# A change to a kernel

A Trainium2 kernel in Tile. Each change is traced through the code before it is run; then its result is given, and at the end why.

## The reference

~~~python
import jax, jax.numpy as jnp
from jax import lax
import numpy as np
D_MODEL = 1024
BATCH = 1
SEQ = 1024
DEPTH = 1
HEAD_DIM = 64
DIL_PAIRS = ((128, 1), (512, 4), (2048, 16))
N_DIL_GROUPS = len(DIL_PAIRS)
HEADS_PER_DIL_GROUP = 4
N_DIL_HEADS = N_DIL_GROUPS * HEADS_PER_DIL_GROUP
DIL_WIDTH = N_DIL_HEADS * HEAD_DIM
DIL_OUT_WIDTH = HEADS_PER_DIL_GROUP * HEAD_DIM
N_FOX_HEADS = 8
FOX_WIDTH = N_FOX_HEADS * HEAD_DIM
FOX_BLOCK = 128
N_BRANCHES = 2
D_FF = -(-8 * D_MODEL // (3 * 256)) * 256
RMS_EPS = 1e-6
NEG_INF = -1e30
ATTN_SCALE = HEAD_DIM ** -0.5
IN_COLS = 3 * DIL_WIDTH + 3 * FOX_WIDTH + N_FOX_HEADS + N_BRANCHES * D_MODEL
kernel_name = 'hybrid_dilated_fox_gated_block'
def rms_norm(x, g):
    xf = x.astype(jnp.float32)
    y = xf * lax.rsqrt(jnp.mean(xf * xf, axis=-1, keepdims=True) + RMS_EPS)
    return (y * g.astype(jnp.float32)).astype(x.dtype)
def alibi_slopes(n):
    return 2.0 ** (-8.0 * jnp.arange(1, n + 1, dtype=jnp.float32) / n)
def dilated_window_attention(q, k, v, window, dilation, slopes):
    b, s, h, dh = q.shape
    w = window // dilation
    span = w * dilation
    s_pad = -(-s // span) * span
    nb = s_pad // span
    pad = ((0, 0), (0, s_pad - s), (0, 0), (0, 0))
    def to_blocks(t):
        return jnp.pad(t, pad).reshape(b, nb, w, dilation, h, dh)
    def with_prev(t):
        prev = jnp.pad(t, ((0, 0), (1, 0), (0, 0), (0, 0), (0, 0), (0, 0)))[:, :-1]
        return jnp.concatenate([prev, t], axis=2)
    qb = to_blocks(q)
    kw = with_prev(to_blocks(k))
    vw = with_prev(to_blocks(v))
    scores = jnp.einsum('bnqrhd,bnkrhd->bnrhqk', qb, kw,
                        preferred_element_type=jnp.float32) * ATTN_SCALE
    qi = jnp.arange(w)[:, None]
    ki = jnp.arange(2 * w)[None, :] - w
    rel = qi - ki
    glob = jnp.arange(nb)[:, None] * w + ki
    valid = ((rel >= 0) & (rel <= w))[None] & (glob >= 0)[:, None, :]
    bias = -slopes[:, None, None] * (rel * dilation).astype(jnp.float32)[None]
    logits = jnp.where(valid[None, :, None, None], scores + bias[None, None, None], NEG_INF)
    m = jnp.max(logits, axis=-1, keepdims=True)
    p = jnp.exp(logits - m)
    denom = jnp.sum(p, axis=-1, keepdims=True)
    lse = (m + jnp.log(denom))[..., 0]
    o = jnp.einsum('bnrhqk,bnkrhd->bnqrhd', (p / denom).astype(v.dtype), vw,
                   preferred_element_type=jnp.float32)
    out = o.reshape(b, s_pad, h, dh)[:, :s]
    lse = lse.transpose(0, 1, 4, 2, 3).reshape(b, s_pad, h)[:, :s]
    return out, lse
def forgetting_attention(q, k, v, log_f):
    b, s, h, dh = q.shape
    c = jnp.cumsum(log_f, axis=1)
    s_pad = -(-s // FOX_BLOCK) * FOX_BLOCK
    nblk = s_pad // FOX_BLOCK
    qb = jnp.pad(q, ((0, 0), (0, s_pad - s), (0, 0), (0, 0)))
    qb = qb.reshape(b, nblk, FOX_BLOCK, h, dh).transpose(1, 0, 2, 3, 4)
    cqb = jnp.pad(c, ((0, 0), (0, s_pad - s), (0, 0)))
    cqb = cqb.reshape(b, nblk, FOX_BLOCK, h).transpose(1, 0, 3, 2)
    ck = c.transpose(0, 2, 1)
    starts = jnp.arange(nblk) * FOX_BLOCK
    kpos = jnp.arange(s)
    def block(args):
        q_blk, c_blk, start = args
        sc = jnp.einsum('bqhd,bkhd->bhqk', q_blk, k,
                        preferred_element_type=jnp.float32) * ATTN_SCALE
        decay = c_blk[..., None] - ck[:, :, None, :]
        qpos = start + jnp.arange(FOX_BLOCK)
        mask = kpos[None, :] <= qpos[:, None]
        p = jax.nn.softmax(jnp.where(mask, sc + decay, NEG_INF), axis=-1)
        return jnp.einsum('bhqk,bkhd->bqhd', p.astype(v.dtype), v,
                          preferred_element_type=jnp.float32)
    out = lax.map(block, (qb, cqb, starts))
    return out.transpose(1, 0, 2, 3, 4).reshape(b, s_pad, h, dh)[:, :s]
def setup_inputs(seed: int = 0) -> dict:
    key = jax.random.key(seed)
    ks = jax.random.split(key, 13)
    f32 = jnp.float32
    def dense(k, shape, fan_in, gain=1.0):
        return jax.random.normal(k, shape, f32) * (gain * fan_in ** -0.5)
    return {
        'x': jax.random.normal(ks[0], (BATCH, SEQ, D_MODEL), f32),
        'norm_mix_g': 1.0 + 0.01 * jax.random.normal(ks[1], (DEPTH, D_MODEL), f32),
        'w_in': dense(ks[2], (DEPTH, D_MODEL, IN_COLS), D_MODEL),
        'b_fgt': jax.random.uniform(ks[3], (DEPTH, N_FOX_HEADS), f32, 1.0, 4.0),
        'b_gate': 0.01 * jax.random.normal(ks[4], (DEPTH, N_BRANCHES * D_MODEL), f32),
        'w_dil_out': dense(ks[5], (DEPTH, DIL_OUT_WIDTH, D_MODEL), DIL_OUT_WIDTH),
        'w_fox_out': dense(ks[6], (DEPTH, FOX_WIDTH, D_MODEL), FOX_WIDTH),
        'w_out': dense(ks[7], (DEPTH, D_MODEL, D_MODEL), D_MODEL),
        'norm_ffn_g': 1.0 + 0.01 * jax.random.normal(ks[8], (DEPTH, D_MODEL), f32),
        'w_ffn_in': dense(ks[9], (DEPTH, D_MODEL, 2 * D_FF), D_MODEL),
        'w_ffn_down': dense(ks[10], (DEPTH, D_FF, D_MODEL), D_FF),
        'norm_final_g': 1.0 + 0.01 * jax.random.normal(ks[11], (D_MODEL,), f32),
    }
def reference(x, norm_mix_g, w_in, b_fgt, b_gate, w_dil_out, w_fox_out, w_out,
              norm_ffn_g, w_ffn_in, w_ffn_down, norm_final_g):
    b, s, _ = x.shape
    slopes = alibi_slopes(N_DIL_HEADS).reshape(N_DIL_GROUPS, HEADS_PER_DIL_GROUP)
    o1 = DIL_WIDTH
    o2 = 3 * DIL_WIDTH
    o3 = o2 + 3 * FOX_WIDTH
    o4 = o3 + N_FOX_HEADS
    for layer in range(DEPTH):
        h = rms_norm(x, norm_mix_g[layer])
        proj = h @ w_in[layer]
        dil = proj[..., :o2].reshape(b, s, 3, N_DIL_GROUPS, HEADS_PER_DIL_GROUP, HEAD_DIM)
        fox = proj[..., o2:o3].reshape(b, s, 3, N_FOX_HEADS, HEAD_DIM)
        f_logit = proj[..., o3:o4].astype(jnp.float32) + b_fgt[layer]
        gates = jax.nn.sigmoid(proj[..., o4:].astype(jnp.float32) + b_gate[layer])
        g_a, g_b = gates[..., :D_MODEL], gates[..., D_MODEL:]
        outs, lses = [], []
        for g, (window, dilation) in enumerate(DIL_PAIRS):
            o_g, lse_g = dilated_window_attention(dil[:, :, 0, g], dil[:, :, 1, g],
                                                  dil[:, :, 2, g], window, dilation, slopes[g])
            outs.append(o_g)
            lses.append(lse_g)
        alpha = jax.nn.softmax(jnp.stack(lses, axis=0), axis=0)
        o_a = jnp.sum(alpha[..., None] * jnp.stack(outs, axis=0), axis=0)
        y_a = o_a.reshape(b, s, DIL_OUT_WIDTH).astype(x.dtype) @ w_dil_out[layer]
        o_b = forgetting_attention(fox[:, :, 0], fox[:, :, 1], fox[:, :, 2],
                                   jax.nn.log_sigmoid(f_logit))
        y_b = o_b.reshape(b, s, FOX_WIDTH).astype(x.dtype) @ w_fox_out[layer]
        merged = (g_a * y_a + g_b * y_b).astype(x.dtype)
        x = x + merged @ w_out[layer]
        h2 = rms_norm(x, norm_ffn_g[layer])
        gu = h2 @ w_ffn_in[layer]
        x = x + (jax.nn.silu(gu[..., :D_FF]) * gu[..., D_FF:]) @ w_ffn_down[layer]
    return rms_norm(x, norm_final_g)
_drawn_inputs = setup_inputs
def setup_inputs(seed=0):
    import zlib
    import numpy as np
    out = dict(_drawn_inputs(seed))
    spreads = {}
    factors = {'norm_mix_g': 8.0, 'b_gate': 30.178, 'norm_ffn_g': 34.111, 'norm_final_g': 31.996}
    for name, (base, spread) in spreads.items():
        noise = np.random.default_rng([zlib.crc32(name.encode()), seed]).standard_normal(out[name].shape)
        drawn = base * np.exp(spread * noise) if base else spread * noise
        out[name] = __import__('jax').numpy.asarray(drawn.astype(out[name].dtype))
    for name, factor in factors.items():
        out[name] = (out[name] * factor).astype(out[name].dtype)
    return out
~~~

## The kernel

This version passes the check below. Parts that the changes do not touch are left out, as marked.

~~~python
from contextlib import ExitStack
import concourse.bass as bass
import concourse.tile as tile
from concourse import bass_isa, mybir
from concourse.masks import make_identity
from concourse._compat import with_exitstack
F32 = mybir.dt.float32
F32R = mybir.dt.float32r
I32 = mybir.dt.int32
AF = mybir.ActivationFunctionType
ALU = mybir.AluOpType
PSUM = bass.MemoryType.PSUM
P = 128
D = 1024
S = 1024
KT = D // P
NT = S // P
HALF = 512
DH = 64
SCALE = DH ** -0.5
EPS = 1e-6
DIL_W = 768
FOX_W = 512
# ... lines 24 to 26 left out
DFF = 2816
NFF = DFF // P
NEG = -1e30
BIG = 1e33
SLOPES = [2.0 ** (-8.0 * k / 12.0) for k in range(1, 13)]
class Pair:
    def __init__(self, hi, lo):
        self.hi, self.lo = hi, lo
    def __getitem__(self, idx):
        return Pair(self.hi[idx], self.lo[idx])
# ... lines 37 to 53 left out
):
# ... lines 55 to 57 left out
    def pool_of(name, bufs, side="left"):
        return tc.tile_pool(name=name, bufs=bufs, side=side, reuse_waits="tile")
    wpool = ctx.enter_context(tc.tile_pool(name="wpool", bufs=2))
    cpool = ctx.enter_context(tc.tile_pool(name="cpool", bufs=1))
    small = ctx.enter_context(tc.tile_pool(name="small", bufs=4))
    right = ctx.enter_context(tc.tile_pool(name="right", bufs=1, side="right")).tile([P, 88], F32, name="right")
# ... lines 64 to 66 left out
    psd = ctx.enter_context(tc.tile_pool(name="psd", bufs=6, space=PSUM))
    psf = ctx.enter_context(tc.tile_pool(name="psf", bufs=2, space=PSUM))
    dpool = ctx.enter_context(tc.tile_pool(name="dpool", bufs=1, space=bass.MemoryType.DRAM))
    o_dram = dpool.tile([6, P, S], F32, name="o_dram")
    uid = [0]
    def nm(s):
        uid[0] += 1
        return f"{s}_{uid[0]}"
    def pd():
        return psd.tile([P, HALF], F32, tag="d", name=nm("pd"))
    def split(hi, lo, src):
        nc.scalar.activation(out=hi, in_=src, func=AF.Copy)
        return nc.vector.tensor_tensor(out=lo, in0=src, in1=hi.bitcast(F32), op=ALU.subtract)
    def mm3(psum, w, m, start, stop):
        nc.tensor.matmul(psum, w.hi, m.hi, start=start, stop=False)
        nc.tensor.matmul(psum, w.hi, m.lo, start=False, stop=False)
        last_mm[0] = nc.tensor.matmul(psum, w.lo, m.hi, start=False, stop=stop)
    last_mm = [None]
    last_w = [None]
    def load_w(src, kt, n, tag="w", bufs=2, pool=None, chunk=None, rpool=None, rbufs=2, shared=0, between=None):
        pool = pool or wpool
        row = -(-n // P) * P
        hi = pool.tile([P, kt, row], F32R, tag=tag + "h", name=nm("wh"), bufs=bufs)
        lo = pool.tile([P, kt, row], F32R, tag=tag + "l", name=nm("wl"), bufs=bufs)
        chunk = chunk or n
        for c0 in range(0, n, chunk):
            cs = slice(c0, min(n, c0 + chunk))
            own = rpool and c0 >= shared
            raw = (rpool if own else wpool).tile([P, kt, cs.stop - c0], F32, tag="wr", name=nm("wr"),
# ... lines 96 to 102 left out
    ident = cpool.tile([P, P], F32, name="ident")
    make_identity(nc, ident[:])
    ones = cpool.tile([P, P], F32, name="ones")
    epst = cpool.tile([P, 1], F32, name="epst")
    nc.gpsimd.memset(epst[:], EPS)
    def load_gain(pool, g):
        t = pool.tile([P, D], F32, tag="gain", name=nm("gain"), bufs=1)
        nc.scalar.dma_start(out=t[:], in_=g.broadcast_to([P, D]))
        return t
    def rstd(ss, by_sqrt):
        def tiny(n):
            return small.tile([P, 1], F32, tag=n, name=nm(n))
# ... lines 115 to 130 left out
    def norm_transpose(xt, gain, hT, col, pool, by_sqrt, bufs=2):
        hn = pool.tile([P, D], F32, tag="hn", name=nm("hn"), bufs=bufs)
        ss = small.tile([P, 1], F32, tag="ss", name=nm("ss"))
# ... lines 134 to 137 left out
        for k0 in range(0, KT, 4):
            pt = psf.tile([P, HALF], F32, tag="f", name=nm("pt"))
# ... lines 140 to 142 left out
            p4 = pt[:].rearrange("p (k t) -> p k t", k=4)
            split(hT.hi[:, k0:k0 + 4, col:col + P], hT.lo[:, k0:k0 + 4, col:col + P], p4)
    def projT1(w, h2, evac, hh):
        pt = pd()
        for k in range(KT):
            mm3(pt[:], w[:, k], h2[hh][:, k], k == 0, k == KT - 1)
        evac(hh, pt)
    def projT(w, h2, evac, kt=KT):
        pt = [pd(), pd()]
        for k in range(kt):
            for hh in range(2):
                m = h2[hh][:, k]
                nc.tensor.matmul(pt[hh][:], w.hi[:, k], m.hi, start=(k == 0), stop=False)
                nc.tensor.matmul(pt[hh][:], w.hi[:, k], m.lo, start=False, stop=False)
            for hh in range(2):
                m = h2[hh][:, k]
                nc.tensor.matmul(pt[hh][:], w.lo[:, k], m.hi, start=False, stop=(k == kt - 1))
        for hh in range(2):
            evac(hh, pt[hh])
    hT_t = hpool.tile([P, 2, KT, S], F32R, name="hT_t")
    hT_all = Pair(hT_t[:, 0], hT_t[:, 1])
    hT = [hT_all[:, :, hh * HALF:(hh + 1) * HALF] for hh in range(2)]
    g_dram = dpool.tile([2 * KT, P, S], F32, name="g_dram")
    fqk_dram = dpool.tile([2, 4, 2, P, S], F32, name="fqk_dram")
    vf_dram = dpool.tile([NT, P, FOX_W], F32, name="vf_dram")
    dqk_dram = dpool.tile([2, 3, 2, P, S], F32, name="dqk_dram")
    vd_dram = dpool.tile([3, NT, P, 256], F32, name="vd_dram")
    STR = ((1, 4, 8), (1, 8, 8))
    def view(t, r):
        return t.rearrange("p (i r) -> p r i", r=r)
    def ahead(pool, c0, dst, dl=1, sc=1.0):
        pf = [psf.tile([P, HALF], F32, tag="f", name=nm("pf")) for _ in range(2)]
        w = load_w(w_in[:, c0:c0 + P], KT, P)
        for hh in range(2):
            for k in range(KT):
                mm3(pf[hh][:], w[:, k], hT[hh][:, k], k == 0, k == KT - 1)
        n = HALF // dl
        st = pool.tile([P, dl, S // dl], F32, tag="fst", name=nm("fst"), bufs=2)
        for hh in range(2):
            nc.scalar.activation(out=st[:, :, hh * n:(hh + 1) * n], in_=view(pf[hh][:], dl), func=AF.Copy, scale=sc)
        nc.scalar.dma_start(out=dst, in_=st[:].rearrange("p r i -> p (r i)"))
    def dil_cols(u, g, a):
        return a * DIL_W + g * 256 + u * P
    TWOS = [[(0, g, a) for g in range(2)] for a in range(2)]
    BESIDE = [(0, 2, 0), (0, 2, 1)] + [(1, g, a) for g in range(3) for a in range(2)]
    B11, B21 = hT[0][:, :4], hT[0][:, 4:]
    B12, B22 = hT[1][:, :4], hT[1][:, 4:]
    def raw_w(src):
        t = wpool.tile([P, KT, P], F32, tag="wr", name=nm("wr"), bufs=2)
        nc.sync.dma_start(out=t[:], in_=src.rearrange("(k p) c -> p k c", p=P))
        return t
    def pair_of(raw):
        w = Pair(*[wpool.tile([P, KT, P], F32R, tag="w" + n, name=nm("w" + n), bufs=2) for n in "hl"])
        split(w.hi[:], w.lo[:], raw)
        return w
    def left_side(pool, rg, ru, bufs):
        def pair(k, tag, bufs):
            return Pair(*[pool.tile([P, k, P], F32R, tag=tag + n, name=nm("w" + n), bufs=bufs) for n in "hl"])
        def fill(w, raw):
            split(w.hi[:], w.lo[:], raw)
            return w
        g1, g2, u1, u2 = rg[:, :4], rg[:, 4:], ru[:, :4], ru[:, 4:]
        S34, A22, A1 = pair(KT, "s34", 1), pair(4, "a22", bufs), pair_of(rg[:])
        s12 = pool.tile([P, KT, P], F32, tag="s", name=nm("s12"), bufs=2)
# ... lines 207 to 209 left out
        s34 = pool.tile([P, KT, P], F32, tag="s", name=nm("s34"), bufs=2)
        nc.gpsimd.tensor_tensor(out=s34[:, :4], in0=g1, in1=u1, op=ALU.subtract)
        nc.gpsimd.tensor_tensor(out=s34[:, 4:], in0=g2, in1=s12[:, 4:], op=ALU.subtract)
        return A1, S12, fill(S34, s34[:]), fill(A22, u2)
    def prod(bank, a, b, first=False):
        for k in range(4):
            w, m = a[:, k], b[:, k]
            for n, (p, q) in enumerate(((w.hi, m.hi), (w.hi, m.lo), (w.lo, m.hi))):
                last_mm[0] = nc.tensor.matmul(bank[:], p, q, start=first and k == 0 and n == 0,
                                              stop=k == 3 and n == 2, skip_group_check=True)
    def projections(pool, T, c, dst, dls, sc, hl=False):
        T1, T2, T3, T4 = T
        o1, o2 = [pool.tile([P, dl, S // dl], F32, tag="qo", name=nm("qo"), bufs=3) for dl in dls]
        n1, n2 = [HALF // dl for dl in dls]
        cc, v2, v3 = [pool.tile([P, HALF], F32, tag=n, name=nm(n), bufs=1) for n in ("cc", "v2", "v3")]
        A1, S12, S34, A22 = left_side(pool, *[raw_w(w_in[:, c0:c0 + P]) for c0 in c], 1)
        b1, b2, b3 = pd(), pd(), pd()
        def copy(out, bank, r=1):
            nc.scalar.activation(out=out, in_=view(bank[:], r), func=AF.Copy, scale=sc)
        def join(out, bank, other, r=1):
            p, q = view(bank[:], r), view(other[:], r)
            if sc == 1.0:
                nc.vector.tensor_tensor(out=out, in0=p, in1=q, op=ALU.add)
            else:
                nc.vector.scalar_tensor_tensor(out=out, in0=p, scalar=sc, in1=q, op0=ALU.mult, op1=ALU.add)
# ... lines 235 to 249 left out
        for o, d in zip((o2, o1), dst[::-1]):
            flat = o[:].rearrange("p r i -> p (r i)")
            if hl:
                hi = pool.tile([P, S], F32R, tag="qh", name=nm("qh"), bufs=1)
# ... lines 254 to 258 left out
    LAG = 3
# ... lines 260 to 263 left out
    def finish(pool, po, den, o):
        dn = pool.tile([P, HALF], F32, tag="den", name=nm("den"), bufs=1)
        rn = pool.tile([P, HALF], F32, tag="rc", name=nm("rc"), bufs=1)
        nc.scalar.activation(out=rn[:], in_=den[:], func=AF.Ln)
        nc.scalar.activation(out=rn[:], in_=rn[:], func=AF.Exp, scale=-1.0)
        nc.vector.tensor_tensor(out=dn[:], in0=den[:], in1=rn[:], op=ALU.mult)
        nc.vector.scalar_tensor_tensor(out=dn[:], in0=dn[:], scalar=2.0, in1=rn[:],
                                       op0=ALU.subtract, op1=ALU.mult)
        nc.vector.scalar_tensor_tensor(out=o, in0=po[:], scalar=-1.0, in1=dn[:],
                                       op0=ALU.mult, op1=ALU.mult)
    def turns(ops):
        done = []
        for two in zip(*ops[::-1]):
            for o, a, b in two:
                def mm():
                    return nc.tensor.matmul(o, a, b, start=True, stop=True)
                if len(done) < 2:
                    done.append(mm())
                else:
                    with tc.issue_after(done[0].ins), tc.issue_after(done[1].ins):
                        mm()
    lf = cpool.tile([P, NT, 8], F32, name="lf")
    negc = cpool.tile([P, NT, 8], F32, name="negc")
    w0_ctx = pool_of("w0", 1, side="right")
    w0pool = w0_ctx.__enter__()
    def load_wv(w, cols):
        for c0, n, at in cols:
            raw = wpool.tile([P, KT, n], F32, tag="wr" if n == P else "wf", name=nm("wr"), bufs=2 if n == P else 1)
            nc.sync.dma_start(out=raw[:], in_=w_in[:, c0:c0 + n].rearrange("(k p) c -> p k c", p=P))
            last = split(w.hi[:, :, at:at + n], w.lo[:, :, at:at + n], raw[:])
        return last
    with pool_of("foxv", 2) as vpool:
        xts = []
        def load_x():
            i = len(xts)
            if i < NT:
                xts.append(vpool.tile([P, D], F32, tag="xt", name=nm("xt"), bufs=4))
                nc.sync.dma_start(out=xts[i][:], in_=x[i * P:(i + 1) * P, :])
# ... lines 302 to 304 left out
        bg = cpool.tile([P, 16], F32, name="bg")
        bf = cpool.tile([P, 8], F32, name="bf")
# ... lines 307 to 312 left out
        def values(i):
            hh, c = divmod(i * P, HALF)
            st = vpool.tile([P, FOX_W], F32, tag="vst", name=nm("vst"), bufs=2)
            n = 256 if i < 2 else FOX_W
            for c0 in range(0, FOX_W, n):
                pv = pd()
                for k in range(KT):
                    mm3(pv[:, :n], hT[hh][:, k, c:c + P], wv[:, k, c0:c0 + n], k == 0, k == KT - 1)
                nc.vector.tensor_copy(st[:, c0:c0 + n], pv[:, :n])
            nc.gpsimd.dma_start(out=vf_dram[i], in_=st[:])
        for i in range(NT):
# ... lines 324 to 326 left out
            if i == NT - 3:
                w0 = Pair(*[w0pool.tile([P, KT, 264], F32R, name=nm("w0"), bufs=1) for _ in range(2)])
# ... lines 329 to 332 left out
    with pool_of("comb1", 1) as tpool:
        hl = tpool.tile([P, 2, 4, 4, HALF], F32R, name="tT1")
        T1, T2, T3, T4 = T = [Pair(hl[:, 0, i], hl[:, 1, i]) for i in range(4)]
        def form(k0):
            ks = slice(k0, k0 + 2)
            f1, f2, f3, f4 = [wpool.tile([P, 2, HALF], F32, tag=t, name=nm("f"), bufs=2)
                              for t in ("wh", "wh", "wl", "wl")]
            def vec(out, p, q, op=ALU.subtract):
                nc.vector.tensor_tensor(out=out[:], in0=p[:], in1=q[:], op=op)
            def back(out, b):
                vec(out, b.hi[:, ks].bitcast(F32), b.lo[:, ks].bitcast(F32), ALU.add)
            def keep(t, f):
                split(t.hi[:, ks], t.lo[:, ks], f[:])
# ... lines 346 to 357 left out
        with pool_of("dilv", 1) as vpool:
            sts = [vpool.tile([P, 512], F32, name=nm("vst"), bufs=1) for _ in range(2)]
            w12 = Pair(*[vpool.tile([P, KT, 512], F32R, name=nm("wv"), bufs=1) for _ in range(2)])
# ... lines 361 to 408 left out
        with pool_of("proj", 1) as upool:
            cums = [upool.tile([P] + d, F32, name=n, bufs=1) for n, d in (
                ("sums", [2, P]), ("az", [NT * 8]), ("u", [NT * 8]), ("t1", [NT * 8]), ("tot", [NT, 8]))]
            for pr in range(0, 4, 2):
                for a in range(2):
                    c0 = FOX0 + a * FOX_W + pr * P
                    projections(upool, T, (c0, c0 + P), [fqk_dram[a, pr + i] for i in range(2)], (1, 1),
                                (SCALE, 1.0)[a], True)
                if pr == 0:
                    decay(*cums)
            for two in TWOS:
                projections(upool, T, [dil_cols(*t) for t in two], [dqk_dram[t] for t in two],
                            [STR[a][g] for u, g, a in two], (SCALE, 1.0)[two[0][2]])
    f_ctx = pool_of("beside", 1)
    fpool = f_ctx.__enter__()
    R0 = fpool.tile([P, 256], F32, name="R0", bufs=1)
    R1 = fpool.tile([P, 2, 256], F32, name="R1", bufs=1)
    R2 = fpool.tile([P, P], F32, name="R2", bufs=1)
    with pool_of("dilm", 1) as mpool:
        ri = mpool.tile([P, 256], I32, name="ri", bufs=1)
        nc.gpsimd.iota(out=ri[:], pattern=[[1, 256]], base=0, channel_multiplier=-1)
        nc.vector.tensor_copy(R0[:], ri[:])
        nc.vector.tensor_scalar(out=R2[:], in0=R0[:, :P], scalar1=8.0, scalar2=None, op0=ALU.mult)
        nc.gpsimd.affine_select(out=R0[:], in_=R0[:], compare_op=ALU.is_ge, fill=BIG, base=0,
                                pattern=[[1, 256]], channel_multiplier=-1)
# ... lines 434 to 437 left out
        odd = mpool.tile([P, P], I32, name="odd", bufs=1)
        oddf = mpool.tile([P, P], F32, name="oddf", bufs=1)
        nc.vector.tensor_scalar(out=odd[:], in0=ri[:, :P], scalar1=1, scalar2=None, op0=ALU.bitwise_and)
        nc.vector.tensor_copy(oddf[:], odd[:])
        nc.vector.scalar_tensor_tensor(out=R2[:], in0=oddf[:], scalar=BIG, in1=R2[:],
                                       op0=ALU.mult, op1=ALU.add)
        r1 = mpool.tile([P, 2, 256], I32, name="r1", bufs=1)
        nc.gpsimd.iota(out=r1[:], pattern=[[-1, 2], [1, 256]], base=0, channel_multiplier=-2)
        nc.vector.tensor_copy(R1[:], r1[:])
        nc.gpsimd.affine_select(out=R1[:], in_=R1[:], compare_op=ALU.is_ge, fill=BIG, base=0,
                                pattern=[[-1, 2], [1, 256]], channel_multiplier=-2)
        nc.gpsimd.affine_select(out=R1[:], in_=R1[:], compare_op=ALU.is_ge, fill=BIG, base=P,
                                pattern=[[1, 2], [-1, 256]], channel_multiplier=2)
    with pool_of("fox", 1) as spool:
        vf = spool.tile([P, NT, 4, 2, DH], F32, name="vf", bufs=1)
        nc.gpsimd.dma_start(out=vf[:].rearrange("p t a b d -> p t (a b d)"), in_=vf_dram.rearrange("t p c -> p t c"))
        def fox_qk(pool, ql, pr):
            qx = [pool.tile([P, S], F32R, tag=f"qx{e}", name=nm("qx"), bufs=1) for e in range(2)]
            kx = [pool.tile([P, S], F32R, tag=f"kx{e}", name=nm("kx"), bufs=1) for e in range(2)]
            for e in range(2):
                q, k = [fqk_dram[a, pr, :, half[e], :] for a in range(2)]
                for to, src in ((kx, k), (qx, (q[0], q[0]))):
                    for i in range(2):
                        nc.scalar.dma_start(out=to[e][half[i], :].bitcast(F32), in_=src[i])
                nc.scalar.dma_start(out=ql[e][:DH, :].bitcast(F32), in_=q[1])
            return qx, ql, kx
        def fox_scores(pool, qk, h, b):
            qx, ql, kx = qk
            e = h % 2
            nj = 4 * b + 4
            width = [HALF - P * max(0, j - 4 * b) for j in range(nj)]
            off = [sum(width[:j]) for j in range(nj + 1)]
            L = pool.tile([P, off[nj]], F32, tag=f"L{b}", name=nm("L"), bufs=2)
            Mx = pool.tile([P, HALF], F32, tag="Mx", name=nm("Mx"), bufs=4)
            for j in range(nj):
                n = max(width[j], 256)
                qs = slice((b + 1) * HALF - n, (b + 1) * HALF)
                pt = pd()
                kj = kx[e][:, j * P:(j + 1) * P]
                nc.tensor.matmul(pt[:, HALF - n:], kj, qx[e][:, qs], start=True, stop=False)
                nc.tensor.matmul(pt[:, HALF - n:], kj, ql[e][:, qs], start=False, stop=True)
                Lj = L[:, off[j]:off[j + 1]]
                c0 = HALF - width[j]
                nc.scalar.activation(out=Lj, in_=pt[:, c0:], func=AF.Identity,
                                     bias=negc[:, j, h:h + 1])
                if j >= 4 * b:
                    nc.gpsimd.affine_select(out=Lj[:, :P], in_=Lj[:, :P], compare_op=ALU.is_ge,
                                            fill=NEG, base=0, pattern=[[1, P]], channel_multiplier=-1)
                if j == 0:
                    if b == 0:
                        nc.vector.tensor_copy(Mx[:, :P], Lj[:, :P])
                else:
                    prev = L[:, c0:HALF] if j == 1 else Mx[:, c0:]
                    nc.vector.tensor_tensor(out=Mx[:, c0:], in0=prev, in1=Lj, op=ALU.max)
            nc.gpsimd.partition_all_reduce(Mx[:], Mx[:], P, bass_isa.ReduceOp.max)
            return L, Mx, width, off
        def fox_exp(sc, b):
            L, Mx, width, off = sc
            nj = 4 * b + 4
            runs = [(j, j + 2) for j in range(0, 4 * b, 2)] + [(j, j + 1) for j in range(4 * b, nj)]
            for j0, j1 in runs:
# ... lines 499 to 501 left out
                if n == 1:
                    nc.vector.tensor_tensor(out=Lr, in0=Lr, in1=Mx[:, c0:], op=ALU.subtract)
                else:
                    L3 = Lr.rearrange("p (a c) -> p a c", a=n)
                    nc.vector.tensor_tensor(out=L3, in0=L3,
                                            in1=Mx[:].unsqueeze(1).broadcast_to([P, n, HALF]),
                                            op=ALU.subtract)
                nc.scalar.activation(out=Lr, in_=Lr, func=AF.Exp)
            for j in range(1, nj):
                c0 = HALF - width[j]
                if j == 1 and c0:
                    nc.vector.tensor_copy(Mx[:, :c0], L[:, :c0])
                prev = L[:, c0:HALF] if j == 1 else Mx[:, c0:]
                nc.vector.tensor_tensor(out=Mx[:, c0:], in0=prev, in1=L[:, off[j]:off[j + 1]], op=ALU.add)
        def fox_values(pool, scs, pr, b):
            nj = 4 * b + 4
            for sc in scs:
                fox_exp(sc, b)
            po, den = pd(), pd()
            for j in range(nj - 1, -1, -1):
                for e in (1, 0):
                    L, _, width, off = scs[e]
                    nc.tensor.matmul(po[half[e], HALF - width[j]:], vf[:, j, pr, e], L[:, off[j]:off[j + 1]],
                                     start=(j == nj - 1), stop=(j == 0), skip_group_check=True)
            for e in (1, 0):
                nc.tensor.matmul(den[half[e], :], ones[:, :64], scs[e][1][:], start=True, stop=True)
            o = pool.tile([P, HALF], F32, tag="o", name=nm("o"), bufs=2)
            finish(pool, po, den, o[:])
            nc.gpsimd.dma_start(out=o_dram[2 + pr, :, b * HALF:(b + 1) * HALF], in_=o[:])
        with pool_of("foxa", 2) as apool:
            pend = None
            ql = [apool.tile([P, S], F32R, name=f"ql{e}", bufs=1) for e in range(2)]
            for e in range(2):
                nc.gpsimd.memset(ql[e][DH:, :].bitcast(F32), 0.0)
            for pr in range(4):
                qk = fox_qk(apool, ql, pr)
                for b in range(2):
                    unit = [fox_scores(apool, qk, 2 * pr + e, b) for e in range(2)], pr, b
                    if pend:
                        fox_values(apool, *pend)
                    pend = unit
            fox_values(apool, *pend)
    for u, g, a in BESIDE:
        ahead(fpool, dil_cols(u, g, a), dqk_dram[u, g, a], STR[a][g], (SCALE, 1.0)[a])
    with pool_of("dil", 1) as spool:
        vd, last_pv = [None, None, None], [None]
        def load_vd(pool, g):
            vd[g] = pool.tile([P, NT, 2, 2, DH], F32, tag=f"vd{g}", name=nm("vd"), bufs=1)
            nc.gpsimd.dma_start(out=vd[g][:].rearrange("p t a b d -> p t (a b d)"),
                                in_=vd_dram[g].rearrange("t p c -> p t c"))
        load_vd(spool, 0)
        load_vd(spool, 1)
        def dil_qk(pool, u):
            qk = [[None, None] for _ in range(3)]
            for g in range(3):
                for a in range(2):
                    qk[g][a] = pool.tile([P, STR[a][g], S // STR[a][g]], F32, tag=f"qk{g}{a}", name=nm("dqk"), bufs=1)
                    nc.scalar.dma_start(out=qk[g][a][:].rearrange("p r i -> p (r i)"), in_=dqk_dram[u, g, a])
            return qk
        def dil_scores(pool, qk, u, b):
            L0, L2, Mx, L1 = [[pool.tile([P] + d, F32, tag=n, name=nm(n), bufs=bufs) for e in range(2)]
                              for n, d, bufs in (("L0", [NT, P], 3), ("L2", [4, P], 3),
                                                 ("Mx", [HALF], 4), ("L1", [2, 2, 256], 3))]
            def rows(g, a, e):
                return qk[g][a][half[e]]
            for jj in range(2):
                pts = [pd(), pd()]
                ms = [P if j < NT - 1 else 64 for j in range(4 * jj, 4 * jj + 4)]
                turns([[(pts[e][:, i * P:i * P + m], rows(0, 1, e)[:, 0, j * P:(j + 1) * P],
                         rows(0, 0, e)[:, 0, j * P + b:j * P + 2 * m:2])
                        for i, (j, m) in enumerate(zip(range(4 * jj, NT), ms))] for e in range(2)])
                for e in range(2):
                    for a, m, w in ((0, 4, P),) if jj == 0 else ((0, 3, P), (3, 1, 64)):
                        nc.vector.scalar_tensor_tensor(
                            out=L0[e][:, 4 * jj + a:4 * jj + a + m, :w], scalar=-SLOPES[2 * u + e],
                            in0=R0[:, b:2 * w:2].unsqueeze(1).broadcast_to([P, m, w]),
                            in1=pts[e][:, a * P:a * P + m * w].rearrange("p (a c) -> p a c", a=m),
                            op0=ALU.mult, op1=ALU.add)
            pts = [pd(), pd()]
            turns([[(pts[e][:, i * P:(i + 1) * P], rows(2, 1, e)[:, b + 2 * i], rows(2, 0, e)[:, b + 2 * i])
                    for i in range(4)] for e in range(2)])
            for e in range(2):
                nc.vector.scalar_tensor_tensor(
                    out=L2[e][:], in0=R2[:].unsqueeze(1).broadcast_to([P, 4, P]), scalar=-SLOPES[8 + 2 * u + e],
                    in1=pts[e][:].rearrange("p (a c) -> p a c", a=4), op0=ALU.mult, op1=ALU.add)
            for r2 in range(2):
                r = b + 2 * r2
                pts = [pd(), pd()]
                turns([[(pts[e][:, kb * 256:kb * 256 + 256], rows(1, 1, e)[:, r + 4 * kb], rows(1, 0, e)[:, r])
                        for kb in range(2)] for e in range(2)])
                for e in range(2):
                    nc.vector.scalar_tensor_tensor(
                        out=L1[e][:, r2], in0=R1[:], scalar=-4.0 * SLOPES[4 + 2 * u + e],
                        in1=pts[e][:].rearrange("p (k i) -> p k i", k=2), op0=ALU.mult, op1=ALU.add)
            scs = list(zip(L0, L1, L2, Mx))
            for sc in scs:
                over_keys(sc, ALU.max)
                nc.gpsimd.partition_all_reduce(sc[3][:], sc[3][:], P, bass_isa.ReduceOp.max)
            return scs
        def by_query(Mx):
            return (Mx[:].rearrange("p (a c) -> p a c", a=NT), Mx[:].rearrange("p (i r) -> p r i", r=2),
                    Mx[:].rearrange("p (m c) -> p c m", c=4))
        def over_keys(sc, op):
            L0, L1, L2, Mx = sc
            M0, M1, M2 = by_query(Mx)
            nc.vector.tensor_copy(M0[:, 0], L0[:, 0, :64])
            nc.vector.tensor_tensor(out=M0[:, 1:], in0=L0[:, 1:, :64], in1=L0[:, :NT - 1, 64:], op=op)
            nc.vector.tensor_tensor(out=M2, in0=M2, in1=L2[:], op=op)
            for kb in range(2):
                nc.vector.tensor_tensor(out=M1, in0=M1, in1=L1[:, :, kb], op=op)
        def dil_exp(sc):
            L0, L1, L2, Mx = sc
            M0, M1, M2 = by_query(Mx)
            nc.vector.tensor_tensor(out=L0[:, :, :64], in0=L0[:, :, :64], in1=M0, op=ALU.subtract)
            nc.vector.tensor_tensor(out=L0[:, :NT - 1, 64:], in0=L0[:, :NT - 1, 64:], in1=M0[:, 1:],
                                    op=ALU.subtract)
            nc.scalar.activation(out=L0[:, :NT - 1], in_=L0[:, :NT - 1], func=AF.Exp)
            nc.scalar.activation(out=L0[:, NT - 1, :64], in_=L0[:, NT - 1, :64], func=AF.Exp)
            nc.vector.tensor_tensor(out=L2[:], in0=L2[:], in1=M2, op=ALU.subtract)
            nc.scalar.activation(out=L2[:], in_=L2[:], func=AF.Exp)
            for kb in range(2):
                nc.vector.tensor_tensor(out=L1[:, :, kb], in0=L1[:, :, kb], in1=M1, op=ALU.subtract)
            nc.scalar.activation(out=L1[:], in_=L1[:], func=AF.Exp)
            over_keys(sc, ALU.add)
        def dil_values(pool, scs, u, b, o):
            for sc in scs:
                dil_exp(sc)
            po, den = pd(), pd()
            todo = []
            for e in (1, 0):
                L0, L1, L2, _ = scs[e]
                p0, p1, p2 = po[half[e], :], *[po[half[e], :].rearrange(*v, **n) for *v, n in (
                    ("p (i r) -> p r i", dict(r=2)), ("p (m c) -> p c m", dict(c=4)))]
                one = [(p1[:, r2], 1, b + 2 * r2 + 4 * kb, L1[:, r2, kb]) for r2 in range(2) for kb in range(2)]
                one += [(p2[:, c2], 2, b + 2 * c2, L2[:, c2]) for c2 in range(4)]
                for j in range(NT):
                    m = P if j < NT - 1 else 64
                    one.append((p0[:, j * 64:j * 64 + m], 0, j, L0[:, j, :m]))
                todo.append(one)
            n = len(todo[0])
            for i in range(n):
                for e, one in zip((1, 0), todo):
                    dst, g, tt, src = one[i]
                    last_pv[0] = nc.tensor.matmul(dst, vd[g][:, tt, u, e], src, start=(i == 0), stop=(i == n - 1),
                                                  skip_group_check=True)
            for e in (1, 0):
                nc.tensor.matmul(den[half[e], :], ones[:, :64], scs[e][3][:], start=True, stop=True)
            finish(pool, po, den, o[:, b::2])
            if b == 1:
                nc.gpsimd.dma_start(out=o_dram[u], in_=o[:])
        with pool_of("dila", 1) as apool:
            pend = None
            for u in range(2):
                qk = dil_qk(apool, u)
                for b in range(2):
                    scs = dil_scores(apool, qk, u, b)
                    if b == 0:
                        o = apool.tile([P, S], F32, tag="o", name=nm("o"), bufs=1)
                    if not pend:
                        load_vd(apool, 2)
                    unit = scs, u, b, o
                    if pend:
                        dil_values(apool, *pend)
                    pend = unit
            dil_values(apool, *pend)
    for i, (br, dt) in enumerate(merge_order):
        n = br * KT + dt
        with tc.issue_after(last_pv[0].ins) if i == 2 * KT - 1 else ExitStack():
            ahead(fpool, GATE0 + n * P, g_dram[n])
    f_ctx.__exit__(None, None, None)
    with pool_of("gates", 2) as mpool:
        def land():
            return mpool.tile([P, S], F32, tag="land", name=nm("land"), bufs=4)
        ohl = {}
        def load_o(br, c0, n):
            o = Pair(mpool.tile([P, n, S], F32R, name=nm("oh"), bufs=1),
                     mpool.tile([P, n, S], F32R, name=nm("ol"), bufs=1))
            for c in range(n):
                raw = land()
                nc.gpsimd.dma_start(out=raw[:], in_=o_dram[c0 + c])
                split(o.hi[:, c], o.lo[:, c], raw[:])
            ohl[br] = o
        def merge(br, dt):
            gt = land()
            nc.sync.dma_start(out=gt[:], in_=g_dram[br * KT + dt])
            nc.scalar.activation(out=gt[:], in_=gt[:], func=AF.Sigmoid,
                                 bias=bg[:, br * 8 + dt:br * 8 + dt + 1])
            if br == 1:
                ms[dt] = mpool.tile([P, S], F32, tag="m", name=nm("m"), bufs=LAG + 2)
            def evac(hh, pt):
                hs = slice(hh * HALF, (hh + 1) * HALF)
                m, g = ms[dt][:, hs], gt[:, hs]
                if br == 1:
                    nc.vector.tensor_tensor(out=m, in0=pt[:], in1=g, op=ALU.mult)
                else:
                    nc.vector.tensor_tensor(out=g, in0=pt[:], in1=g, op=ALU.mult)
                    nc.vector.tensor_tensor(out=m, in0=m, in1=g, op=ALU.add)
                    split(hT[hh].hi[:, dt], hT[hh].lo[:, dt], m)
            wsrc, kt = ((w_dil_out, 2), (w_fox_out, 4))[br]
            w = load_w(wsrc[:, dt * P:(dt + 1) * P], kt, P)
            projT(w, [ohl[br][:, :, hh * HALF:(hh + 1) * HALF] for hh in range(2)], evac, kt)
        load_o(1, 2, 4)
        ms = {}
        for n, (br, dt) in enumerate(merge_order):
            merge(br, dt)
            if n == 0:
                load_o(0, 0, 2)
    x1_dram = dpool.tile([NT, P, D], F32, name="x1_dram")
    x_ctx = pool_of("xpool", 1, side="right")
    x1 = x_ctx.__enter__().tile([P, NT, D], F32, name="x1")
    with pool_of("wout", 2) as mpool:
        gain2 = load_gain(mpool, norm_ffn_g)
        for c0 in range(0, D, HALF):
# ... lines 715 to 717 left out
                def mms(t, k):
                    mm3(pts[t][:], hT[hh][:, k, t * P:(t + 1) * P], ws[k // 2][:, k % 2], k == 0, k == KT - 1)
                def take(t):
                    xs = x1[:, 4 * hh + t, c0:c0 + HALF]
                    nc.vector.tensor_tensor(out=xs, in0=pts[t][:], in1=xs, op=ALU.add)
                    if c0 > 0:
                        nc.scalar.dma_start(out=x1_dram[4 * hh + t], in_=x1[:, 4 * hh + t, :])
                        norm_transpose(x1[:, 4 * hh + t, :], gain2, hT[hh], t * P, mpool, True, 4)
# ... lines 726 to 745 left out
    a_dram = dpool.tile([NFF, P, S], F32, name="a_dram")
    t_ctx = pool_of("comb", 1)
    tT = t_ctx.__enter__().tile([P, 2, 3, 4, HALF], F32R, name="tT")
    T2, T3, T4 = [Pair(tT[:, 0, i], tT[:, 1, i]) for i in range(3)]
    T1 = B12
    def from_bank(out, bank, other, op=ALU.add):
        nc.vector.tensor_tensor(out=out, in0=bank[:], in1=other[:], op=op)
    PLAIN = 2
    k_ctx = pool_of("keep", 1, side="right")
    f1 = k_ctx.__enter__().tile([P, 4, HALF], F32, name="f1")
    with pool_of("first", 2) as fpool:
        def plain(j):
            sg = [fpool.tile([P, HALF], F32, tag="sg", name=nm("sg")) for _ in range(2)]
            a = fpool.tile([P, S], F32, tag="a", name=nm("a"))
            def evac_g(hh, pt):
                nc.scalar.activation(out=sg[hh][:], in_=pt[:], func=AF.Sigmoid)
                nc.vector.tensor_tensor(out=sg[hh][:], in0=pt[:], in1=sg[hh][:], op=ALU.mult)
            def evac_u(hh, pt):
                nc.vector.tensor_tensor(out=a[:, hh * HALF:(hh + 1) * HALF], in0=pt[:], in1=sg[hh][:],
                                        op=ALU.mult)
# ... lines 766 to 774 left out
        f2, f3, f4 = [fpool.tile([P, 4, HALF], F32, name=nm("f"), bufs=1) for _ in range(3)]
        def vec(out, p, q, op=ALU.subtract):
            nc.vector.tensor_tensor(out=out[:], in0=p[:], in1=q[:], op=op)
        def back(out, b):
            vec(out, b.hi.bitcast(F32), b.lo.bitcast(F32), ALU.add)
# ... lines 780 to 794 left out
    with pool_of("up", 1) as fpool:
        def tmp(n):
            return fpool.tile([P, HALF], F32, tag=n, name=nm(n), bufs=1)
        def up(j):
            A1, S12, S34, A22 = left_side(fpool, *[raw_w(w_ffn_in[:, c:c + P]) for c in (j * P, DFF + j * P)], 2)
            b1, b2, b3 = pd(), pd(), pd()
            a = fpool.tile([P, S], F32, tag="a", name=nm("a"), bufs=2)
# ... lines 802 to 832 left out
    with pool_of("down", 1) as fpool:
        acc = fpool.tile([P, NT, D], F32, name="acc", bufs=1)
        for gi, grp in enumerate(groups):
# ... lines 836 to 844 left out
            for t in range(NT):
                sq = [None, None]
                if last:
                    xf = fpool.tile([P, D], F32, tag="xf", name=nm("xf"), bufs=3)
                if gi == 3:
                    xr = fpool.tile([P, D], F32, tag="xf", name=nm("xr"), bufs=3)
                    nc.gpsimd.dma_start(out=xr[:], in_=x1_dram[t])
                for ch in range(2):
# ... lines 853 to 861 left out
                    if last:
                        sq[ch] = small.tile([P, 1], F32, tag="sq", name=nm("sq"))
# ... lines 864 to 867 left out
                if last:
                    ss = small.tile([P, 1], F32, tag="ss", name=nm("ss"))
# ... lines 870 to 880 left out
_INS = ['x', 'norm_mix_g', 'w_in', 'b_fgt', 'b_gate', 'w_dil_out', 'w_fox_out', 'w_out',
        'norm_ffn_g', 'w_ffn_in', 'w_ffn_down', 'norm_final_g']
_OUTS = [((1, 1024, 1024), 'float32')]
def kernel(**inputs):
# ... lines 885 to 891 left out
    for name in _INS:
        a = _np.ascontiguousarray(inputs[name])
        arrays[f"in_{name}_dram"] = a
        args.append(nc.dram_tensor(f"in_{name}_dram", a.shape, _mybir.dt.from_np(a.dtype), kind="ExternalInput").ap())
    for i, (shape, dtype) in enumerate(_OUTS):
        dt = _mybir.dt.from_np(_np.dtype(dtype))
        args.append(nc.dram_tensor(f"out_{i}_dram", shape, dt, kind="ExternalOutput").ap())
# ... lines 899 to 904 left out
~~~

## The check

Each version is built for the chip and then run in the instruction-level simulator with its race detector on. The run must end, and the outputs must be finite and agree with the reference within bounds. A version can fail by a data race, a semaphore race, a deadlock, NaN or inf, wrong values, a read of memory that it has not written, or a refusal by the build. The simulator fills memory that was never written with NaN and refuses most reads of bytes that still belong to an earlier tile. Tile gives a tile its slot at its first write; tiles of one tag take their slots in the order in which the code first writes them, while other ready work may be reordered; a deadlock over slots is found when the kernel is built. The race detector takes semaphore waits and drains, with what follows from them, as order. Queue order serves between TensorE's matmuls and transposes, except in the row-tile case below; on another engine it does not order a compute instruction's write after an earlier compute instruction's read, whatever the distance. It also counts as data races, when nothing orders them, two engines on one PSUM bank and 32-partition quadrant, reads included; two matmuls from different row tiles of one tiling mode into one bank and quadrant; and two Pool instructions in which different Q7 cores both read or both write the same 16 partitions, the cores being counted from each operand's start partition. A wait on an engine's compute instruction covers its earlier compute instructions. Most reads of SBUF or PSUM bytes last written under another tensor's name are refused, padding included.

## Change 1, to the kernel above

~~~diff
--- before.py
+++ after.py
@@ -177,10 +177,10 @@
             for k in range(KT):
                 mm3(pf[hh][:], w[:, k], hT[hh][:, k], k == 0, k == KT - 1)
         n = HALF // dl
-        st = pool.tile([P, dl, S // dl], F32, tag="fst", name=nm("fst"), bufs=2)
         for hh in range(2):
-            nc.scalar.activation(out=st[:, :, hh * n:(hh + 1) * n], in_=view(pf[hh][:], dl), func=AF.Copy, scale=sc)
-        nc.scalar.dma_start(out=dst, in_=st[:].rearrange("p r i -> p (r i)"))
+            st = pool.tile([P, dl, n], F32, tag="fst", name=nm("fst"), bufs=2)
+            nc.scalar.activation(out=st[:], in_=view(pf[hh][:], dl), func=AF.Copy, scale=sc)
+            nc.scalar.dma_start(out=dst.rearrange("p (r i) -> p r i", r=dl)[:, :, hh * n:(hh + 1) * n], in_=st[:])
     def dil_cols(u, g, a):
         return a * DIL_W + g * 256 + u * P
     TWOS = [[(0, g, a) for g in range(2)] for a in range(2)]
@@ -448,8 +448,8 @@
                                 pattern=[[-1, 2], [1, 256]], channel_multiplier=-2)
         nc.gpsimd.affine_select(out=R1[:], in_=R1[:], compare_op=ALU.is_ge, fill=BIG, base=P,
                                 pattern=[[1, 2], [-1, 256]], channel_multiplier=2)
-    with pool_of("fox", 1) as spool:
-        vf = spool.tile([P, NT, 4, 2, DH], F32, name="vf", bufs=1)
+    with pool_of("attention", 1) as apool:
+        vf = apool.tile([P, NT, 4, 2, DH], F32, tag="v", name="vf", bufs=1)
         nc.gpsimd.dma_start(out=vf[:].rearrange("p t a b d -> p t (a b d)"), in_=vf_dram.rearrange("t p c -> p t c"))
         def fox_qk(pool, ql, pr):
             qx = [pool.tile([P, S], F32R, tag=f"qx{e}", name=nm("qx"), bufs=1) for e in range(2)]
@@ -528,40 +528,34 @@
             o = pool.tile([P, HALF], F32, tag="o", name=nm("o"), bufs=2)
             finish(pool, po, den, o[:])
             nc.gpsimd.dma_start(out=o_dram[2 + pr, :, b * HALF:(b + 1) * HALF], in_=o[:])
-        with pool_of("foxa", 2) as apool:
-            pend = None
-            ql = [apool.tile([P, S], F32R, name=f"ql{e}", bufs=1) for e in range(2)]
-            for e in range(2):
-                nc.gpsimd.memset(ql[e][DH:, :].bitcast(F32), 0.0)
-            for pr in range(4):
-                qk = fox_qk(apool, ql, pr)
-                for b in range(2):
-                    unit = [fox_scores(apool, qk, 2 * pr + e, b) for e in range(2)], pr, b
-                    if pend:
-                        fox_values(apool, *pend)
-                    pend = unit
-            fox_values(apool, *pend)
-    for u, g, a in BESIDE:
-        ahead(fpool, dil_cols(u, g, a), dqk_dram[u, g, a], STR[a][g], (SCALE, 1.0)[a])
-    with pool_of("dil", 1) as spool:
+        pend = None
+        ql = [apool.tile([P, S], F32R, tag=f"ql{e}", name=f"ql{e}", bufs=1) for e in range(2)]
+        for e in range(2):
+            nc.gpsimd.memset(ql[e][DH:, :].bitcast(F32), 0.0)
+        for pr in range(4):
+            qk = fox_qk(apool, ql, pr)
+            for b in range(2):
+                unit = [fox_scores(apool, qk, 2 * pr + e, b) for e in range(2)], pr, b
+                if pend:
+                    fox_values(apool, *pend)
+                pend = unit
+        for u, g, a in BESIDE:
+            ahead(fpool, dil_cols(u, g, a), dqk_dram[u, g, a], STR[a][g], (SCALE, 1.0)[a])
         vd, last_pv = [None, None, None], [None]
-        def load_vd(pool, g):
-            vd[g] = pool.tile([P, NT, 2, 2, DH], F32, tag=f"vd{g}", name=nm("vd"), bufs=1)
-            nc.gpsimd.dma_start(out=vd[g][:].rearrange("p t a b d -> p t (a b d)"),
+        def load_vd(g):
+            nc.gpsimd.dma_start(out=vd[g].rearrange("p t a b d -> p t (a b d)"),
                                 in_=vd_dram[g].rearrange("t p c -> p t c"))
-        load_vd(spool, 0)
-        load_vd(spool, 1)
         def dil_qk(pool, u):
             qk = [[None, None] for _ in range(3)]
             for g in range(3):
                 for a in range(2):
-                    qk[g][a] = pool.tile([P, STR[a][g], S // STR[a][g]], F32, tag=f"qk{g}{a}", name=nm("dqk"), bufs=1)
+                    qk[g][a] = pool.tile([P, STR[a][g], S // STR[a][g]], F32, tag=f"{'q' if g else 'k'}{'l' if g > 1 else 'x'}{a}",
+                                         name=nm("dqk"), bufs=1)
                     nc.scalar.dma_start(out=qk[g][a][:].rearrange("p r i -> p (r i)"), in_=dqk_dram[u, g, a])
             return qk
         def dil_scores(pool, qk, u, b):
-            L0, L2, Mx, L1 = [[pool.tile([P] + d, F32, tag=n, name=nm(n), bufs=bufs) for e in range(2)]
-                              for n, d, bufs in (("L0", [NT, P], 3), ("L2", [4, P], 3),
-                                                 ("Mx", [HALF], 4), ("L1", [2, 2, 256], 3))]
+            L0, L2, L1 = [ring[n][2 * b:2 * b + 2] for n in ("L0", "L2", "L1")]
+            Mx = [pool.tile([P, HALF], F32, tag="Mx", name=nm("Mx"), bufs=4) for e in range(2)]
             def rows(g, a, e):
                 return qk[g][a][half[e]]
             for jj in range(2):
@@ -623,7 +617,7 @@
                 nc.vector.tensor_tensor(out=L1[:, :, kb], in0=L1[:, :, kb], in1=M1, op=ALU.subtract)
             nc.scalar.activation(out=L1[:], in_=L1[:], func=AF.Exp)
             over_keys(sc, ALU.add)
-        def dil_values(pool, scs, u, b, o):
+        def dil_values(pool, scs, u, b):
             for sc in scs:
                 dil_exp(sc)
             po, den = pd(), pd()
@@ -646,24 +640,33 @@
                                                   skip_group_check=True)
             for e in (1, 0):
                 nc.tensor.matmul(den[half[e], :], ones[:, :64], scs[e][3][:], start=True, stop=True)
-            finish(pool, po, den, o[:, b::2])
-            if b == 1:
-                nc.gpsimd.dma_start(out=o_dram[u], in_=o[:])
-        with pool_of("dila", 1) as apool:
-            pend = None
-            for u in range(2):
-                qk = dil_qk(apool, u)
-                for b in range(2):
-                    scs = dil_scores(apool, qk, u, b)
-                    if b == 0:
-                        o = apool.tile([P, S], F32, tag="o", name=nm("o"), bufs=1)
-                    if not pend:
-                        load_vd(apool, 2)
-                    unit = scs, u, b, o
-                    if pend:
-                        dil_values(apool, *pend)
-                    pend = unit
-            dil_values(apool, *pend)
+            o = pool.tile([P, HALF], F32, tag="o", name=nm("o"), bufs=2)
+            finish(pool, po, den, o[:])
+            nc.gpsimd.dma_start(out=o_dram[u, :, b * HALF:(b + 1) * HALF], in_=o[:])
+        dims = dict(L0=[NT, P], L2=[4, P], L1=[2, 2, 256])
+        ring = {n: [apool.tile([P] + d, F32, tag=n if n == "L0" else "d" + n, name=nm(n), bufs=4 if n == "L2" else 2)
+                    for _ in range(4 if n == "L2" else 2)] for n, d in dims.items()}
+        def over():
+            return apool.tile([P, 3 * S], F32, tag="L1", name=nm("over"), bufs=2)
+        for u in range(2):
+            qk = dil_qk(apool, u)
+            for b in range(2):
+                scs = dil_scores(apool, qk, u, b)
+                if u == b == 0:
+                    fox_values(apool, *pend)
+                    pend = None
+                    vd01 = apool.tile([P, 2, NT, 2, 2, DH], F32, tag="v", name="vd01", bufs=1)
+                    ov1, ov2 = over(), over()
+                    vd[:] = vd01[:, 0], vd01[:, 1], ov1[:, :2 * S].rearrange("p (t a b d) -> p t a b d", t=NT, a=2, b=2)
+                    for g in range(3):
+                        load_vd(g)
+                    ring["L0"] += [t.rearrange("p (a b) -> p a b", a=NT) for t in (ov1[:, 2 * S:], ov2[:, 2 * S:])]
+                    ring["L1"] += [ov2[:, i * S:(i + 1) * S].rearrange("p (a b c) -> p a b c", a=2, b=2)
+                                   for i in range(2)]
+                if pend:
+                    dil_values(apool, *pend)
+                pend = scs, u, b
+        dil_values(apool, *pend)
     for i, (br, dt) in enumerate(merge_order):
         n = br * KT + dt
         with tc.issue_after(last_pv[0].ins) if i == 2 * KT - 1 else ExitStack():
@@ -679,7 +682,11 @@
             for c in range(n):
                 raw = land()
                 nc.gpsimd.dma_start(out=raw[:], in_=o_dram[c0 + c])
-                split(o.hi[:, c], o.lo[:, c], raw[:])
+                if br == 0:
+                    split(*[t[:, c].rearrange("p (i b) -> p b i", b=2) for t in (o.hi, o.lo)],
+                          raw[:].rearrange("p (b i) -> p b i", b=2))
+                else:
+                    split(o.hi[:, c], o.lo[:, c], raw[:])
             ohl[br] = o
         def merge(br, dt):
             gt = land()
~~~

### Trace

1. Hunks in order.
 - `ahead`: `fst` becomes one `[P, dl, HALF // dl]` tile per `hh`, with two DMAs into a rearranged `dst`.
 - Pools `fox`, `foxa`, `dil` and `dila` become one pool, `attention`. `vf` takes tag `v`, and `ql{e}` gets explicit tags.
 - The last `fox_values` moves behind `BESIDE` and the first `dil_scores`.
 - `load_vd` fills views. `dil_qk` uses tags kx/qx/ql. L0, L2 and L1 come from `ring`.
 - `dil_values` writes a half-size `o` and stores it to half of `o_dram[u]`. `over()` tiles take tag `L1`.
 - `load_o` re-interleaves for `br == 0`.

2. `ahead`, shapes. With dl=8, n=64, `view(pf[hh][:], 8)` is [128, 8, 64], equal to `st`. The destination is `(r i)` with r=8 and i=128, sliced 0:64 for hh=0 and 64:128 for hh=1. The old tile had the same `[r][i]` layout, flattened. With dl=4, n=128, i=256; with dl=1, n=512, i=1024. Every element of `dst` is written once. The source is 2 KiB per partition. For dl=8 the DMA runs are 256 B, and both access patterns have three dimensions. `fst` has two slots, and each is released by its own DMA. The layout is unchanged.

3. Who reads `dqk_dram` in halves? `dil_qk` reads all of `dqk_dram[u, g, a]` after both half writes in program order. Tile orders those accesses through the DRAM tile, with completion semaphores.

4. Tag sizes in bytes per partition.
 - `v`: vf is 8·4·2·64·4 = 16384, and vd01 is 2·8·2·2·64·4 = 16384.
 - qx, kx, ql: 6 × 4096 = 24576.
 - `L0`: fox is (512+384+256+128)·4 = 5120, dil 4096, two slots, 10240.
 - `L1`: fox is (4·512+1280)·4 = 13312, `over` 12288, two slots, 26624.
 - dL2 is 4·2048 = 8192, and dL1 2·4096 = 8192.
 - Mx 8192, o 4096, den 2048, rc 2048.
 - Sum: 110592.

5. Does it fit? Outside the pool: `hT_t` 65536; wpool wh, wl, wr 24576; beside 1024+2048+512+4096 = 7680; cpool about 1664; right 352. With 110592 that makes 210400. The Trainium skill's SBUF page gives about 208 KiB, 212992 bytes, usable. About 2592 bytes remain for `small` (four slots of perhaps 32 bytes per tag) and `wf`. `w0` has 264 columns, so `wf` looks like the 8-column piece, 256 bytes. The lines that call `load_wv` and close `w0` are left out, so the total is near the limit and not fully formed. The printed tiles fit.

6. Slots at the hand-over: does an early dil tile wait on a tile whose last reader comes later? At the end of the fox loop `pend` is (3, b=1). It holds both `L1` slots, two of four `Mx`, and `vf`. Unit (3,0) was consumed inside iteration (3,1), so both `L0` slots are releasable. `dil_qk(0)` writes kx0/kx1 (g=0), qx0/qx1 (g=1) and ql0/ql1 (g=2); their last fox readers are matmuls of `fox_scores(…, 7, 1)`, already emitted. `dil_scores(0,0)` writes two `L0`, two `dL2`, two `dL1` and two free `Mx`. None needs what `pend` holds.

7. Then `fox_values` runs, and releases `L1`, `v` and two `Mx`. Only afterwards does `load_vd` write vd01 (tag `v`) and ov1. ov2 is first written in `dil_scores(0,1)`. Tag `L1` therefore sees ov1 then ov2, in two slots with nothing live. No cycle forms.

8. Ring by trip.
 - (0,0): index 0:2; then fox_values; the second guard sees `pend = None`.
 - (0,1): `2 * b:2 * b + 2` = 2:4, present because the L0 and L1 lists were extended in (0,0) and L2 has four tiles from the start; then dil_values(0,0).
 - (1,0): rewrites 0:2, after dil_values(0,0) in program order; then dil_values(0,1).
 - (1,1): rewrites 2:4, after dil_values(0,1); then dil_values(1,0); the tail does (1,1).
 Each rewrite of a persistent tile is a WAR that Tile orders with semaphores. Mx holds two pending and two new, within four.

9. Do the carved regions overlap? ov1: [0, 2048) is vd[2] (8·2·2·64 = 2048 elements), [2048, 3072) is L0. ov2: [0,1024) and [1024,2048) are the two L1, [2048,3072) is L0. They are disjoint. vd01[:, 0] and [:, 1] have shape [128, 8, 2, 2, 64], as `vd[g][:, tt, u, e]` expects.

10. Reads of unwritten or foreign bytes? In L0, block 7 columns 64: is never written. `dil_exp` reads `L0[:, :NT - 1]` in full and `L0[:, NT - 1, :64]`; `over_keys` uses `L0[:, :NT - 1, 64:]`; the matmul takes `:m` with m=64 at j=7. Hence the stale columns stay unread. L1 is written by r2=0 and 1 over both kb, and L2 by one instruction. The ql tiles are rewritten on all 128 partitions before dil reads, so the memset zeros are not relied on.

11. Pool engine neighbours: the ql memset starts at partition 64, so its cores differ from those of a full-partition Pool write. Could it land on `dilm` iota bytes? `dilm` holds ri 1024, odd and oddf 512 each, r1 2048: 4096 bytes. `v`, the first tag, takes 16384 bytes; how the builder lays out tags is not printed. In any case Tile orders reuse of released bytes. In dil the ql slots get only DMA writes.

12. PSUM: `dil_values` still uses po and den from psd, released by `finish`. Moving fox_values adds no held bank, since the score banks are evacuated inside `dil_scores`. psf is used only by `ahead` here, two at a time.

13. Values: position i of `o` is query 2i+b, since scores take `b:…:2` and `finish` formerly wrote `o[:, b::2]`. The store puts it at b·512+i. `load_o(0, 0, 2)` reads `(b i)` into `(i b)` viewed as [b, i], so raw[b·512+i] goes to column 2i+b. Fox rows 2..5 use `br == 1` and the plain path. The mapping is restored.

14. Legality of that split: the operands are [128, 2, 512] in SBUF, 4-byte, with last step 2, on ScalarE and VectorE, starting at partition 0. `hi.bitcast(F32)` keeps the element size. Element alignment holds.

15. Call signatures: `dil_values(apool, scs, u, b)` matches three items of `pend`, and fox `pend` also has three. `last_pv` is set before the gate loop uses it. The removed pool boundary loses its reuse waits, but the same tags supply them through tile releases.

16. Weighing: no step led to a race, a cycle or a wrong index. The riskiest new access is the write of ov1/ov2 into the fox `L1` slots, closed by `fox_values(apool, *pend)` standing before `ov1, ov2 = over(), over()`. The remaining doubt is the narrow space margin. The forecast is that the version passes.

Verdict before the run: it passes the check (chance of passing: 80 in 100).

### Result

The version passed the check. It also gave the right result on a Trainium2 chip.

## Why change 1 passed

A near version produced NaN or inf:

~~~text
NonfiniteError: dt.float32@L0_499_3682_set:[[1024, 128], [1, 896]]_acted has 1 nonfinite elements, 0.0008719308035714285%
~~~

From that version to this one (the hunks that bear on the fault; 3 others are left out):

~~~diff
--- before.py
+++ after.py
@@ -555,5 +555,5 @@
             return qk
         def dil_scores(pool, qk, u, b):
-            L0, L2, L1 = [[slot(n) for e in range(2)] for n in ("L0", "L2", "L1")]
+            L0, L2, L1 = [ring[n][2 * b:2 * b + 2] for n in ("L0", "L2", "L1")]
             Mx = [pool.tile([P, HALF], F32, tag="Mx", name=nm("Mx"), bufs=4) for e in range(2)]
             def rows(g, a, e):
@@ -641,16 +641,12 @@
             for e in (1, 0):
                 nc.tensor.matmul(den[half[e], :], ones[:, :64], scs[e][3][:], start=True, stop=True)
-            finish(pool, po, den, o[:, b::2])
-            if b == 1:
-                nc.gpsimd.dma_start(out=o_dram[u], in_=o[:])
+            o = pool.tile([P, HALF], F32, tag="o", name=nm("o"), bufs=2)
+            finish(pool, po, den, o[:])
+            nc.gpsimd.dma_start(out=o_dram[u, :, b * HALF:(b + 1) * HALF], in_=o[:])
         dims = dict(L0=[NT, P], L2=[4, P], L1=[2, 2, 256])
-        ring = {n: [apool.tile([P] + d, F32, tag=n if n == "L0" else "d" + n, name=nm(n), bufs=2)
-                    for _ in range(2)] for n, d in dims.items()}
-        turn = dict.fromkeys(ring, 0)
-        def slot(n):
-            turn[n] += 1
-            return ring[n][(turn[n] - 1) % 3]
-        def over(n):
-            return apool.tile([P, n], F32, tag="L1", name=nm("over"), bufs=2)
+        ring = {n: [apool.tile([P] + d, F32, tag=n if n == "L0" else "d" + n, name=nm(n), bufs=4 if n == "L2" else 2)
+                    for _ in range(4 if n == "L2" else 2)] for n, d in dims.items()}
+        def over():
+            return apool.tile([P, 3 * S], F32, tag="L1", name=nm("over"), bufs=2)
         for u in range(2):
             qk = dil_qk(apool, u)
@@ -661,16 +657,14 @@
                     pend = None
                     vd01 = apool.tile([P, 2, NT, 2, 2, DH], F32, tag="v", name="vd01", bufs=1)
-                    ov1, ov2 = over(3 * S), over(3 * S - HALF)
+                    ov1, ov2 = over(), over()
                     vd[:] = vd01[:, 0], vd01[:, 1], ov1[:, :2 * S].rearrange("p (t a b d) -> p t a b d", t=NT, a=2, b=2)
                     for g in range(3):
                         load_vd(g)
-                    for n, t in (("L0", ov1[:, 2 * S:]), ("L1", ov2[:, S:2 * S]), ("L2", ov2[:, 2 * S:])):
-                        d = dims[n]
-                        ring[n].append(t.rearrange("p (a b c) -> p a b c", a=2, b=2) if len(d) == 3 else
-                                       t.rearrange("p (a b) -> p a b", a=d[0]))
-                    o = ov2[:, :S]
+                    ring["L0"] += [t.rearrange("p (a b) -> p a b", a=NT) for t in (ov1[:, 2 * S:], ov2[:, 2 * S:])]
+                    ring["L1"] += [ov2[:, i * S:(i + 1) * S].rearrange("p (a b c) -> p a b c", a=2, b=2)
+                                   for i in range(2)]
                 if pend:
                     dil_values(apool, *pend)
-                pend = scs, u, b, o
+                pend = scs, u, b
         dil_values(apool, *pend)
     for i, (br, dt) in enumerate(merge_order):
~~~

The place most likely to break is the life of the score tiles. `dil_scores(apool, qk, u, b)` runs before `dil_values` consumes the pending unit, so four L0, four L1 and four L2 tiles are live. `ring` holds persistent tiles. Tile gives them no fresh slot per unit and only keeps their accesses in program order, so a rewrite that stands before the pending reads wins.

`ring[n][2 * b:2 * b + 2]` keeps it right. Units alternate in b, so the pending unit owns the other half. Each half is rewritten only after its `dil_values`. The list holds four entries by unit (0,1), through `ring["L0"] +=`, `ring["L1"] +=` and four `dL2` tiles.

The near version took `ring[n][(turn[n] - 1) % 3]`. Unit (0,0) got entries 0 and 1; unit (0,1) got 2 and 0. Its e=1 scores overwrote entry 0 before unit (0,0) had used its e=0 scores. The exponential then took one head's scores less another's maximum, or values already exponentiated.

The message's 896 columns fit `L0[:, :NT - 1]` (7 × 128), the output of `func=AF.Exp`. One element in 114688 is 0.000872%. Overflow to inf is likely; the message does not name the unit. The overwrite rule comes from the code and Tile's program-order dependencies.

The trace in hindsight. The forecast was right. Step 8 decided it: it ran all four trips and placed each rewrite after the matching `dil_values`. Steps 9 and 13 closed the carved regions and the query order.

Step 6 is false in "their last fox readers are matmuls of `fox_scores(…, 7, 1)`": kx0, qx0 and ql0 are indexed by e = h % 2, so their last reader is h=6; only the e=1 tiles end at h=7. Step 14 is false in giving the operands "last step 2": `raw` viewed as `(b i)` has last step 1; only hi and lo have 2.

The recount of steps 4 and 5 gives 110592 and 210400 bytes. Step 5 rested on left-out lines for `w0` and `wf`, and guessed `small`; the successful build settles that space doubt.

To carry over. When pool tiles with a per-unit slot become a hand-indexed ring in a loop that scores one unit ahead, count the entries live at once and check that each index is rewritten only after the pending unit's reads in program order.
